# A change to a kernel

A Trainium2 kernel in raw Bass. Each change is traced through the code before it is run; then its result is given, and at the end why.

## The inputs

From the reference program:

~~~python
D_MODEL = 1024
BATCH = 1
SEQ = 256
DEPTH = 1
DEC_BATCH = 1
DEC_SEQ = 32
PAST_LEN = 256
CHUNK = 64
Q_BLOCK = 128
ATT_WIDTH = D_MODEL // 2
HEAD_DIM = 64
N_HEADS = ATT_WIDTH // HEAD_DIM
IDX_HEADS = 8
IDX_DIM = 64
TOPK_MAX = 256
POOL_WIDTH = D_MODEL - ATT_WIDTH
POOL_WINDOWS = (2, 4, 8, 16)
POOL_GROUPS = 4
POOL_GROUP_WIDTH = POOL_WIDTH // POOL_GROUPS
POOL_PAST = 15
N_EXPERTS = 32
TOP_K = 4
D_FF = D_MODEL
SWIGLU_LIMIT = 7.0
SWIGLU_ALPHA = 1.702
LN_EPS = 1e-5
DEEPNORM_ALPHA = (2 * DEPTH) ** 0.25
DEEPNORM_BETA = (8 * DEPTH) ** -0.25
Q_OFF = 0
K_OFF = Q_OFF + N_HEADS * HEAD_DIM
V_OFF = K_OFF + HEAD_DIM
QI_OFF = V_OFF + HEAD_DIM
KI_OFF = QI_OFF + IDX_HEADS * IDX_DIM
WI_OFF = KI_OFF + IDX_DIM
U_OFF = WI_OFF + IDX_HEADS
IN_COLS = U_OFF + POOL_WIDTH
kernel_name = "hymba_dsa_pool_moe_deepnorm_stream"
_drawn_inputs = setup_inputs
def setup_inputs(seed: int = 0) -> dict:
    key = jax.random.key(seed)
    ks = jax.random.split(key, 24)
    f32 = jnp.float32
    nrm = lambda k, shape: jax.random.normal(k, shape, f32)
    w_in = nrm(ks[7], (DEPTH, D_MODEL, IN_COLS)) * D_MODEL ** -0.5
    w_in = w_in.at[:, :, V_OFF:QI_OFF].multiply(DEEPNORM_BETA)
    return {
        'x_prompt': nrm(ks[0], (BATCH, SEQ, D_MODEL)),
        'x_sample': nrm(ks[1], (DEC_BATCH, DEC_SEQ, D_MODEL)),
        'cache_k': nrm(ks[2], (DEPTH, DEC_BATCH, PAST_LEN, HEAD_DIM)),
        'cache_v': nrm(ks[3], (DEPTH, DEC_BATCH, PAST_LEN, HEAD_DIM)),
        'cache_kidx': nrm(ks[4], (DEPTH, DEC_BATCH, PAST_LEN, IDX_DIM)),
        'state_pool': nrm(ks[5], (DEPTH, DEC_BATCH, POOL_PAST, POOL_WIDTH)),
        'ln0_g': 1.0 + 0.02 * nrm(ks[6], (D_MODEL,)),
        'ln0_b': 0.02 * nrm(ks[8], (D_MODEL,)),
        'w_in': w_in,
        'w_o': nrm(ks[9], (DEPTH, D_MODEL, D_MODEL)) * (D_MODEL ** -0.5) * DEEPNORM_BETA,
        'pool_w': nrm(ks[10], (DEPTH, POOL_GROUPS, POOL_GROUP_WIDTH, POOL_GROUP_WIDTH)) * POOL_GROUP_WIDTH ** -0.5,
        'pool_scale': 1.0 + 0.02 * nrm(ks[11], (DEPTH, POOL_WIDTH)),
        'ln1_g': 1.0 + 0.02 * nrm(ks[12], (DEPTH, D_MODEL)),
        'ln1_b': 0.02 * nrm(ks[13], (DEPTH, D_MODEL)),
        'w_router': nrm(ks[14], (DEPTH, D_MODEL, N_EXPERTS)) * D_MODEL ** -0.5,
        'b_router': 0.01 * nrm(ks[15], (DEPTH, N_EXPERTS)),
        'w1': nrm(ks[16], (DEPTH, N_EXPERTS, D_MODEL, 2 * D_FF)) * D_MODEL ** -0.5,
        'b1': 0.01 * nrm(ks[17], (DEPTH, N_EXPERTS, 2 * D_FF)),
        'w2': nrm(ks[18], (DEPTH, N_EXPERTS, D_FF, D_MODEL)) * (D_FF ** -0.5) * DEEPNORM_BETA,
        'b2': 0.01 * nrm(ks[19], (DEPTH, N_EXPERTS, D_MODEL)),
        'ln2_g': 1.0 + 0.02 * nrm(ks[20], (DEPTH, D_MODEL)),
        'ln2_b': 0.02 * nrm(ks[21], (DEPTH, D_MODEL)),
    }
def setup_inputs(seed=0):
    import zlib
    import numpy as np
    out = dict(_drawn_inputs(seed))
    spreads = {}
    factors = {'pool_scale': 3.45,
     'b_router': 3.426,
     'b1': 8.0,
     'b2': 8.0,
     'ln2_g': 2.946,
     'ln2_b': 2.749}
    for name, (base, spread) in spreads.items():
        noise = np.random.default_rng([zlib.crc32(name.encode()), seed]).standard_normal(out[name].shape)
        drawn = base * np.exp(spread * noise) if base else spread * noise
        out[name] = __import__('jax').numpy.asarray(drawn.astype(out[name].dtype))
    for name, factor in factors.items():
        out[name] = (out[name] * factor).astype(out[name].dtype)
    return out
~~~

## The kernel

This version passes the check below. Parts that the changes do not touch are left out, as marked.

~~~python
from contextlib import ExitStack
import concourse.bass as bass
from concourse import mybir
F32 = mybir.dt.float32
F32R = mybir.dt.float32r
BF16 = mybir.dt.bfloat16
I32 = mybir.dt.int32
ALU = mybir.AluOpType
ACT = mybir.ActivationFunctionType
AX = mybir.AxisListType.X
P = 128
CHUNK = 64
HEAD_DIM = 64
N_HEADS = 8
POOL_PAST = 15
WINDOWS = (2, 4, 8, 16)
TOP_K = 4
LIMIT = 7.0
SWIGLU_ALPHA = 1.702
LN_EPS = 1e-5
RESIDUAL = 2.0 ** 0.25
HIDDEN_KEY = -1.0e30
TAKEN = -3.0e38
ROUND = 8388608.0
BLK = 64
def encoder_kernel(nc, ins, outs):
# ... lines 27 to 30 left out
    S, D = x_prompt.shape[1:]
    TS = x_sample.shape[1]
    PAST = cache_k.shape[2]
    NE = w_router.shape[2]
    F = w2.shape[2]
    IN = w_in.shape[2]
    KT = D // P
    TOK = S + TS
    NT = 3
    TOKP = NT * P
    tiles = [(0, P, P), (P, P, 2 * P), (S, TS, PAST + TS)]
    topk = [min(256, S // 4)] * 2 + [min(256, (PAST + TS) // 4)]
    assert (S, TS, D, F, PAST, KT) == (2 * P, 32, 1024, 1024, 2 * P, 8)
    K_OFF = N_HEADS * HEAD_DIM
    QI_OFF = K_OFF + 2 * HEAD_DIM
    KI_OFF = QI_OFF + N_HEADS * HEAD_DIM
    U_OFF = KI_OFF + HEAD_DIM + N_HEADS
    KW = HEAD_DIM + N_HEADS
    LAST_BLK = -(-TOK // BLK)
    MAXM = TOK * TOP_K // BLK + 2
    MAXP = NE + MAXM
    SLOT = 2 * 2 * F
    NSLOT = 6
    WIDE_PAIR = 4
    MIX_W = D * TS // P
    UW = POOL_PAST + S + POOL_PAST + TS
    U_S = POOL_PAST + S
    with ExitStack() as ctx:
        def sb(name, shape, dt=F32):
            return ctx.enter_context(nc.sbuf_tensor(name, shape, dt))
        def sem(name):
            return ctx.enter_context(nc.semaphore(name))
# ... lines 63 to 74 left out
        before = sb("before", [P, P], BF16)
# ... lines 76 to 79 left out
        gate_cols = sb("gate_cols", [P, 3])
        ln0T = sb("ln0T", [P, 2, KT])
        shift = sb("shift", [P, NT])
        stats = sb("stats", [P, NT, 2, 6])
# ... lines 84 to 104 left out
        BP = KT * D + NT * D
# ... lines 106 to 114 left out
        def carve(base, n):
            at = used[0]
            used[0] += n
            return base[:, at:at + n]
        uext = carve(late, 4 * UW).rearrange("p (g n) -> p g n", g=4)
        attT = carve(late, 4 * TOK).rearrange("p (k t) -> p k t", k=4)
        lnb = carve(late, 2 * D).rearrange("p (i n) -> p i n", i=2)
        assert used[0] >= SLOT
        tokT = carve(late, KT * TOK).rearrange("p (k t) -> p k t", k=KT)
        w_router_sb = carve(late, KT * NE).rearrange("p (k n) -> p k n", k=KT)
        w_idx, row_max, neg_max, row_sum, row_inv, max8 = (
# ... lines 126 to 129 left out
        spare = ring[:, 2:6, :].rearrange("p s n -> p (s n)")
        qiT = carve(spare, 4 * TOK).rearrange("p (i t) -> p i t", i=4)
        kiT2 = carve(spare, S + PAST + TS)
        kvT = carve(spare, TOK)
        kwT = carve(spare, TOK)
        relu_sb = carve(spare, 4 * 288).rearrange("p (b h n) -> p b h n", b=2, h=2)
        cache_rows = carve(spare, 2 * P).rearrange("p (c d) -> p c d", c=2)
# ... lines 137 to 141 left out
        assert used[0] == 2 * SLOT
        qT = carve(spare, 4 * TOK).rearrange("p (i t) -> p i t", i=4)
        kT2 = carve(spare, S + PAST + TS)
        probsT = carve(spare, 2 * 8 * P)
        bias_round = probsT.bitcast(BF16)[0:2 * NE, 0:3 * F]
        head_of = carve(spare, N_HEADS * HEAD_DIM)[0:N_HEADS, :]
        cache_vr = carve(spare, 2 * HEAD_DIM).rearrange("p (c d) -> p c d", c=2)
        diffT = carve(spare, 4 * TOK).rearrange("p (g t) -> p g t", g=4)
        rcount = carve(spare, 4 * 16).rearrange("p (g n) -> p g n", g=4)
        probs = carve(spare, 8 * 288)
# ... lines 152 to 168 left out
        ps = ctx.enter_context(nc.psum_tensor("ps", [P, 8, 512], F32))
# ... lines 170 to 188 left out
        result = [sem(f"result{t}") for t in range(NT)]
        tokT_sb_v = sem("tokT_sb_v")
        ln_in = [sem(f"ln_in{i}") for i in range(3)]
        w_in_in = [sem(f"w_in_in{i}") for i in range(3)]
# ... lines 193 to 207 left out
        ln_done = sem("ln_done")
        tokT_ps = sem("tokT_ps")
        tokT_sb = sem("tokT_sb")
        proj_ps = sem("proj_ps")
# ... lines 212 to 293 left out
        def col(e):
            return slice(e, e + 1) if isinstance(e, int) else bass.ds(e, 1)
        def expert_of(engine, p):
            engine.wait_ge(passes_ready, 1)
            return engine.value_load(passes[0:1, col(p)], min_val=0, max_val=NE - 1)
        def offset_of(engine, p):
            return engine.value_load(passes[0:1, col(p + MAXP)], min_val=0, max_val=LAST_BLK * BLK)
        def last_wide(engine):
            engine.wait_ge(count_ready, 1)
            return engine.value_load(passes[0:1, 2 * MAXP:2 * MAXP + 1], min_val=NE // 2 - 2, max_val=MAXP // 2 - 2)
        def last_pass(engine):
            return 2 * last_wide(engine) + 3
# ... lines 306 to 321 left out
        def w1_part(e, s):
            return w1_v[e, s // 2, :, s % 2 * SLOT:(s % 2 + 1) * SLOT]
        def feature(k):
            return slice(k // 4 * 512 + k % 4, (k // 4 + 1) * 512, 4)
        def spot(k):
            return k % 4 * 2 + k // 4
        def quads(w, q):
            return w.rearrange("p (m c) -> p m c", c=4)[:, :, 2 * q:2 * q + 2]
        def proj_bank(i):
            return 4 + (i % 3 if i < 10 else i % 2)
        scored = [(t, pair) for pair in range(4) for t in range(2)] + [(2, pair) for pair in range(4)]
        def share_ps(t):
            return ps[:, 6, 0:4 * tiles[t][1]]
        def qk_bank(h):
            return ps[:, h % 3, :]
        block = ctx.enter_context(nc.Block())
        @block.sync
        def _(sp):
            for t in range(2):
                sp.dma_start(rows[:, t, :], x_views[0][:, t, :]).then_inc(x_in[t], 16)
            sp.wait_ge(zero_rows, 1)
            sp.dma_start(rows[0:TS, 2, :], x_views[1]).then_inc(x_in[2], 16)
            sp.dma_start(ln0T[:, 0, :], ln0_g.rearrange("(p j) -> p j", j=KT)).then_inc(ln0T_in, 16)
            sp.dma_start(ln0T[:, 1, :], ln0_b.rearrange("(p j) -> p j", j=KT)).then_inc(ln0T_in, 16)
            w_in_v = w_in[0].rearrange("(p j) n -> p j n", j=KT)
            for i, (a, b) in enumerate(chunks):
# ... lines 348 to 379 left out
            for off, dram in ((0, k_sample), (HEAD_DIM, v_sample), (P, kidx_sample)):
                sp.dma_start(dram[0, 0], kv_rows[0:TS, 2, off:off + HEAD_DIM]).then_inc(rows_out, 16)
            sp.wait_ge(proj_ps, 10)
            sp.dma_start(w_o_sb, w_o[0].rearrange("(k p) n -> p k n", p=P)).then_inc(w_o_in, 16)
# ... lines 384 to 402 left out
            def first_half(i, e, odd, wide):
                base, ready, free = (late[:, :], w_in_odd, odd_free) if odd else \
                    (ring[:, 0:2, :].rearrange("p s n -> p (s n)"), w_in_slot, slot_free)
                if wide:
                    sp.wait_ge(free[0], i + 1)
                    sp.wait_ge(free[1], i + 1)
                    sp.dma_start(base, w1_v[col(e), 0].rearrange("e p n -> p (e n)")).then_inc(ready[0], 16)
                    return
                for s in range(2):
                    sp.wait_ge(free[s], i + 1)
                    sp.dma_start(base[:, s * SLOT:(s + 1) * SLOT], w1_part(col(e), s).rearrange("e p n -> p (e n)"))\
                        .then_inc(ready[s], 16)
            def rest(p, e, wide):
                for s in (2, 4) if wide else (2, 3, 4, 5):
                    if wide:
                        src = w1_v[col(e), 1] if s == 2 else w2_whole[col(e)]
                        dst = ring[:, s:s + 2, :]
                        sp.wait_ge(slot_free[s + 1], p)
                    else:
                        src = w1_part(col(e), s) if s < 4 else w2_v[col(e), s - 4]
                        dst = ring[:, s, :]
                    sp.wait_ge(slot_free[s], p)
                    sp.dma_start(dst, src.rearrange("e p n -> p (e n)")).then_inc(w_in_slot[s], 16)
            def in_order_of_release(i):
                even = expert_of(sp, 2 * i + 2)
                first_half(i, even, False, False)
                rest(2 * i + 1, expert_of(sp, 2 * i + 1), False)
                first_half(i, expert_of(sp, 2 * i + 3), True, False)
                rest(2 * i + 2, even, False)
            def in_order_of_use(i, wide):
                rest(2 * i + 1, expert_of(sp, 2 * i + 1), wide)
                even = expert_of(sp, 2 * i + 2)
                first_half(i, even, False, wide)
                rest(2 * i + 2, even, wide)
                first_half(i, expert_of(sp, 2 * i + 3), True, wide)
# ... lines 438 to 482 left out
                                  .broadcast_to([N_HEADS, N_HEADS, HEAD_DIM])).then_inc(const_ready, 1)
            pool.wait_ge(proj_sb, len(order))
            pool.wait_ge(stateT_sb, 1)
            pool.wait_ge(proj_ps, len(order))
            src, dst, step = uext, sums_a, 0
            for level in range(4):
                back = 1 << level
                a = 2 * back - 1
                nc.gpsimd.tensor_tensor(dst[:, level:4, a:UW], src[:, level:4, a:UW],
                                        src[:, level:4, a - back:UW - back], ALU.add).then_inc(pool_step, 1)
                step += 1
                pool.wait_ge(pool_step, step)
                src, dst = dst, (sums_b if dst is sums_a else sums_a)
            pool.wait_ge(bias_left, 1)
            pool.wait_ge(proj_ps, len(order))
            nc.gpsimd.tensor_copy(bias_parts, bias_f).then_inc(bias_ready, 1)
            pool.wait_ge(ln_in[2], 32)
            with pool.Fori(WIDE_PAIR, last_wide(pool)) as i:
                for first, p in ((w_in_slot, 2 * i + 1), (w_in_odd, 2 * i + 2)):
                    for s in (2, 4):
                        pool.wait_ge(w_in_slot[s], 16 * (p + 1))
                        pool.sem_inc(w_in_slot[s + 1], 16)
                    pool.wait_ge(first[0], 16 * (i + 2))
                    pool.sem_inc(first[1], 16)
            pool.wait_ge(scaled, 1)
            nc.gpsimd.tensor_tensor(out_acc[:, 0, :], out_acc[:, 0, :], ln2[:, 1, :], ALU.add).then_inc(result[0], 1)
        @block.tensor
        def _(pe):
            mm = nc.tensor.matmul
            tr = nc.tensor.transpose
            def rows_to_tokT(ready):
                for t, (t0, n, _) in enumerate(tiles):
                    if t >= 1:
                        keep_warm(3)
                    pe.wait_ge(normed, t + 1)
                    for j in range(KT):
                        last = tr(ps[:, t * 2 + j // 4 if t < 2 else 4, (j % 4) * P:(j % 4) * P + n] if t < 2 else
                                  ps[:, 4, j * TS:(j + 1) * TS],
                                  rows[0:n, t, j:D:KT], ident[0:n, 0:n])
                        if t < 2 and j % 4 == 3:
                            last.then_inc(ready, 1)
                    if t == 2:
                        last.then_inc(ready, 1)
            def keep_warm(n, bank=7):
                for _ in range(n):
                    mm(ps[:, bank, 0:P], ident[:, :], ident[:, :], start=True, stop=True)
            pe.wait_ge(ident_ready, 1)
            keep_warm(12)
            rows_to_tokT(tokT_ps)
            def project(i):
                c0, w = order[i]
                chunk = chunk_of[i]
                c0 -= chunks[chunk][0]
                pe.wait_ge(w_in_in[chunk], 16)
                if i == 0:
                    pe.wait_ge(tokT_sb_v, 4)
                    pe.wait_ge(tokT_sb, 1)
                if i >= 3:
                    pe.wait_ge(proj_sb, max(k for k in range(i) if proj_bank(k) == proj_bank(i)) + 1)
                for j in range(KT):
                    last = mm(ps[0:w, proj_bank(i), 0:TOK], w_in_sb[chunk][:, j, c0:c0 + w], tokT[:, j, :],
                              start=(j == 0), stop=(j == KT - 1))
                last.then_inc(proj_ps, 1)
            keep_warm(12)
            def turn_heads():
                pe.wait_ge(proj_sb, 1)
                for t, (t0, n, _) in enumerate(tiles):
                    last = tr(ps[0:n, 7, t * KW:(t + 1) * KW], kwT[0:KW, t0:t0 + n], ident[0:KW, 0:KW])
                last.then_inc(kvrow_ps, 1)
            def turn_kv():
                pe.wait_ge(proj_sb, 6)
                pe.wait_ge(kvrow_sb, 2)
                for t, (t0, n, _) in enumerate(tiles):
                    last = tr(ps[0:n, 7, t * P:(t + 1) * P], kvT[:, t0:t0 + n], ident[:, :])
                last.then_inc(kvrow_ps, 1)
            def turn_cache():
                pe.wait_ge(cache_in, 48)
                pe.wait_ge(kvrow_sb, 4)
                for c in range(2):
                    last = tr(ps[:, 7, c * P:(c + 1) * P], cache_rows[:, c, :], ident[:, :])
                last.then_inc(cacheT_ps, 1)
# ... lines 564 to 596 left out
            def logits_of(t):
                t0, n, nk = tiles[t]
                k0 = 0 if t < 2 else S
                for h in range(N_HEADS):
                    done = N_HEADS * t + h
                    if h >= 3:
                        pe.wait_ge(qk_used, done - 2)
                    elif h == 0 and t >= 1:
                        pe.wait_ge(qk_used, done)
                    r = slice(h % 2 * HEAD_DIM, (h % 2 + 1) * HEAD_DIM)
                    mm(qk_bank(h)[0:n, 0:nk], qT[r, h // 2, t0:t0 + n], kT2[r, k0:k0 + nk],
                       start=True, stop=True).then_inc(qk_ps, 1)
            pe_groups = [0]
            def attend(t):
# ... lines 611 to 615 left out
                for c in range(nl):
                    lw = min(P, nk - c * P)
                    for hg in range(2):
# ... lines 619 to 626 left out
                        pe_groups[0] += 1
                keep_warm(3, bank=2)
                pe.wait_ge(probsT_sb, pe_groups[0])
                pe.wait_ge(inv_ready, t + 1)
# ... lines 631 to 649 left out
            def mix(t, ks, start, stop):
                t0, n, _ = tiles[t]
                w = 512 if t < 2 else MIX_W
                for k in ks:
                    for part in range(D // w):
                        dst = ps[0:n, 4 * t + part, :] if t < 2 else ps[part * TS:(part + 1) * TS, 2, 0:w]
                        mixed = attT if k < 4 else tokT
                        last = mm(dst, mixed[:, k, t0:t0 + n], w_o_sb[:, k, part * w:(part + 1) * w],
                                  start=(start and k == ks[0]), stop=(stop and k == ks[-1]))
                if stop:
                    last.then_inc(wo_ps, 1)
# ... lines 661 to 688 left out
            pe.wait_ge(pool_diff, 1)
            pe.wait_ge(lastu_sb, 1)
            for g in range(4):
                if g >= 2:
                    pe.wait_ge(poolT_sb, g - 1)
                mm(ps[:, 4 + g % 2, 0:TOK], pool_w_sb[:, g, :], diffT[:, g, :],
                   start=True, stop=True).then_inc(poolmm_ps, 1)
            pe.wait_ge(poolT_sb, 4)
            mix(0, pool_ks, False, True)
            attend(2)
            mix(1, pool_ks, True, False)
            pe.wait_ge(att_ready, 2)
            mix(1, att_ks, False, True)
            def rows_to_ps(t, banks):
                _, n, _ = tiles[t]
                pe.wait_ge(ln_done, NT + t + 1)
                for j in range(KT):
                    dst = ps[:, banks[j // 4], (j % 4) * P:(j % 4) * P + n] if t < 2 \
                        else ps[:, banks[0], j * n:(j + 1) * n]
                    last = tr(dst, rows[0:n, t, j:D:KT], ident[0:n, 0:n])
                    if t < 2 and j % 4 == 3:
                        last.then_inc(h1T_ps, 1)
                if t == 2:
                    last.then_inc(h1T_ps, 1)
            def route(t, copies):
                t0, n, _ = tiles[t]
                pe.wait_ge(h1T_sb, copies)
                for j in range(KT):
                    last = mm(ps[0:n, t // 2, t * NE:(t + 1) * NE], tokT[:, j, t0:t0 + n], w_router_sb[:, j, :],
                              start=(j == 0), stop=(j == KT - 1))
                return last
            pe.wait_ge(share_sb, NT)
            rows_to_ps(0, (6, 7))
            mix(2, pool_ks, True, False)
            pe.wait_ge(att_ready, 3)
            mix(2, att_ks, False, True)
            route(0, 2)
            keep_warm(4)
            rows_to_ps(1, (4, 5))
            keep_warm(4)
            route(1, 4).then_inc(router_ps, 1)
            keep_warm(4)
            rows_to_ps(2, (3,))
            keep_warm(4)
            pe.wait_ge(const_ready, 9)
            pe.wait_ge(gates_ready, 1)
            for t in range(2):
                for u in range(t + 1):
                    last = mm(ps[:, 4, t * NE:(t + 1) * NE], ones_b[:, :] if u < t else before[:, :],
                              chosen_b[:, u, :], start=(u == 0), stop=(u == t))
            last.then_inc(prefix_ps, 1)
            route(2, 5).then_inc(router_ps, 1)
            keep_warm(3)
            pe.wait_ge(pick_first, 1)
            def gather_first(t, stop):
                for g in range(2):
                    last = mm(ps[g * BLK:(g + 1) * BLK, 2, :], pick0[:, t, 0, :], rows[:, t, g * 512:(g + 1) * 512],
                              start=(t == 0), stop=stop)
                return last
            gather_first(0, False)
            gather_first(1, False)
            pe.wait_ge(gates_ready, 2)
            for u in range(NT):
                mm(ps[:, 5, 0:NE], before[:, :] if u == 2 else ones_b[:, :], chosen_b[:, u, :],
                   start=(u == 0), stop=(u == 2))
            for u in range(NT):
                total = mm(ps[:, 5, NE:2 * NE], ones_b[:, :], chosen_b[:, u, :],
                           start=(u == 0), stop=(u == 2))
            total.then_inc(prefix_ps, 1)
            keep_warm(4)
            pe.wait_ge(pick_ready, 1)
            gather_first(2, True).then_inc(x_first, 1)
            keep_warm(2)
            def gather_rows(one, ready, want, done, e):
                pe.wait_ge(ready, want)
                for t in range(NT):
                    for part in range(3):
                        for g in range(2):
                            last = mm(ps[g * BLK:(g + 1) * BLK, 2, :], one[:, t, 0, :],
                                      rows_b[:, t, part, g * 512:(g + 1) * 512],
                                      start=(t == 0 and part == 0), stop=(t == NT - 1 and part == 2))
                last.then_inc(done, 1)
            def turn_x(ready, want, done):
                pe.wait_ge(ready, want)
                for c in range(4):
                    last = tr(ps[:, 2, c * P:(c + 1) * P], gx[:, c:512:4], ident[:, :])
                last.then_inc(done, 1)
            def half_of(w, c, g):
                return w[:, c * F:(c + 1) * F].rearrange("p (m g q) -> p m g q", g=2, q=4)[:, :, g, :]
# ... lines 778 to 801 left out
            def turn_h():
                for c in range(4):
                    last = tr(ps_hT[:, c * P:(c + 1) * P], h_sb[:, c:512:4], ident[:, :])
                return last
# ... lines 806 to 820 left out
            def turn_half(q):
                pe.wait_ge(half_h, q + 1)
                for c in (2 * q, 2 * q + 1):
                    last = tr(ps[:, 7, c * P:(c + 1) * P], h_sb[:, c:512:4], ident[:, :])
                last.then_inc(half_turned, 1)
            def down_half(q, h):
                pe.wait_ge(half_hT, q + 1)
                for c in (2 * q, 2 * q + 1):
                    for g in range(2):
                        last = mm(ps_y[g * BLK:(g + 1) * BLK, :], hT[:, c, h, :],
                                  w2_t[:, h, c, g * 512:(g + 1) * 512],
                                  start=False, stop=(q == 1 and h == 1 and c == 3))
                return last
            def turn_pick(src, dst, gates_of, done):
                for t in range(NT):
                    mm(dst[:, t * P:(t + 1) * P], src[:, t].rearrange("p h s -> p (h s)"), ident_b[:, :],
                       start=True, stop=True)
                for t in range(NT):
                    last = mm(dst[:, TOKP:TOKP + 3], src[:, t].rearrange("p h s -> p (h s)"),
                              gate_b[:, :, t, gates_of], start=(t == 0), stop=(t == NT - 1))
                last.then_inc(done, 1)
            def combine(t, done, dst=ps_c):
                for g in range(2):
                    last = mm(dst[:, g, :], giveT[:, t * P:(t + 1) * P], y_sb[:, g * 512:(g + 1) * 512],
                              start=True, stop=True)
                last.then_inc(done, 1)
# ... lines 847 to 853 left out
            def expert(e, i, odd, last=False):
                pe.wait_ge(sel_ready, e + 1)
                up_products(xT, e, i, odd)
                if last:
# ... lines 858 to 860 left out
                    combine(2, comb_done[2], dst=ps_sum[2])
                    keep_warm(2, bank=4)
                    pe.wait_ge(last_give, 1)
                    turn_half(0)
                    keep_warm(3, bank=4)
                    for g in range(2):
                        a = 2 * F + g * 512
# ... lines 868 to 906 left out
            def start_sum(t, e):
                n = tiles[t][1]
                for u in ((0,), (2, 1), ())[t]:
                    pe.wait_ge(acc_done[u], e + 1)
                for g in range(2):
                    mm(ps_sum[t][0:n, g, :], ident[0:n, 0:n], out_acc[0:n, t, g * 512:(g + 1) * 512],
                       start=True, stop=False)
            def add_last(t):
                n = tiles[t][1]
                for g in range(2):
                    r = slice(g * BLK, (g + 1) * BLK)
                    last = mm(ps_sum[t][0:n, g, :], last_giveT[r, t * P:t * P + n], last_y[r, :], start=False, stop=True)
                last.then_inc(sum_ps[t], 1)
            expert(2 * end_wide + 3, end_wide + 1, True, last=True)
        @block.scalar
        def _(act):
            copy = nc.scalar.copy
            def sqrt_of(base, ts=range(NT)):
                for t in ts:
                    n = tiles[t][1]
                    act.wait_ge(var_ready, base + t + 1)
                    nc.scalar.activation(std[0:n, t:t + 1], veps[0:n, t:t + 1], ACT.Sqrt).then_inc(std_ready, 1)
            def tokT_copies(src, done, banks, parts=range(5)):
                for i in parts:
                    act.wait_ge(src, i + 1)
                    if i < 4:
                        t, q = i // 2, i % 2
                        copy(tokT[:, 4 * q:4 * q + 4, t * P:(t + 1) * P],
                             ps[:, banks[i], :].rearrange("p (j t) -> p j t", j=4)).then_inc(done, 1)
                    else:
                        copy(tokT[:, :, S:TOK],
                             ps[:, banks[i], 0:KT * TS].rearrange("p (j t) -> p j t", j=KT)).then_inc(done, 1)
            for t, (_, n, _) in enumerate(tiles):
                sqrt_of(0, (t,))
                act.wait_ge(norm_ready, t + 1)
                nc.scalar.activation(rows[0:n, t, :], rows[0:n, t, :], ACT.Identity, scale=rstd[0:n, t:t + 1],
                                     bias=shift[0:n, t:t + 1]).then_inc(normed, 1)
            act.wait_ge(ln0T_in, 32)
            act.wait_ge(tokT_ps, 5)
            for j in range(KT):
                last = nc.scalar.activation(tokT[:, j, S:TOK], ps[:, 4, j * TS:(j + 1) * TS], ACT.Identity,
                                            scale=ln0T[:, 0, j:j + 1], bias=ln0T[:, 1, j:j + 1])
            last.then_inc(tokT_sb, 1)
            def take(i):
                c0, w = order[i]
                bank = ps[:, proj_bank(i), :]
                act.wait_ge(proj_ps, i + 1)
                if i in (0, 5):
                    lo, raw = (kiT2, kwT) if i == 0 else (kT2, kvT)
                    for half in range(2):
                        r = slice(half * HEAD_DIM, (half + 1) * HEAD_DIM)
                        copy(lo[r, 0:S], bank[0:HEAD_DIM, 0:S])
                        copy(lo[r, S + PAST:S + PAST + TS], bank[0:HEAD_DIM, S:TOK])
                    copy(raw[0:w, :], bank[0:w, 0:TOK]).then_inc(proj_sb, 1)
                elif i < 5:
                    copy(qiT[:, i - 1, :], bank[:, 0:TOK]).then_inc(proj_sb, 1)
                elif i < 10:
                    copy(qT[:, i - 6, :], bank[:, 0:TOK]).then_inc(proj_sb, 1)
                else:
                    g = i - 10
                    copy(uext[:, g, POOL_PAST:U_S], bank[:, 0:S])
                    copy(uext[:, g, U_S + POOL_PAST:UW], bank[:, S:TOK]).then_inc(proj_sb, 1)
            def heads_rows():
                act.wait_ge(kvrow_ps, 1)
                copy(kv_rows[:, 0:2, P:P + KW], ps[:, 7, 0:2 * KW].rearrange("p (t n) -> p t n", t=2)).then_inc(kvrow_sb, 1)
                copy(kv_rows[0:TS, 2, P:P + KW], ps[0:TS, 7, 2 * KW:3 * KW]).then_inc(kvrow_sb, 1)
            def kv_rows_copies():
                act.wait_ge(kvrow_ps, 2)
                copy(kv_rows[:, 0:2, 0:P], ps[:, 7, 0:2 * P].rearrange("p (t n) -> p t n", t=2)).then_inc(kvrow_sb, 1)
                copy(kv_rows[0:TS, 2, 0:P], ps[0:TS, 7, 2 * P:3 * P]).then_inc(kvrow_sb, 1)
            def cache_copies():
                act.wait_ge(cacheT_ps, 1)
                for half in range(2):
                    r = slice(half * HEAD_DIM, (half + 1) * HEAD_DIM)
                    copy(kT2[r, S:S + PAST], ps[0:HEAD_DIM, 7, 0:PAST])
                    last = copy(kiT2[r, S:S + PAST], ps[HEAD_DIM:P, 7, 0:PAST])
                last.then_inc(cacheT_sb, 1)
            def relu_of(i):
                t, _ = scored[i]
                _, n, nk = tiles[t]
                act.wait_ge(idx_ps, i + 1)
                if i >= 2:
                    act.wait_ge(idx_used, i - 1)
                b = i % 2
                nc.scalar.activation(relu_sb[0:n, b, :, 0:nk], ps[0:n, 2 * b:2 * b + 2, 0:nk],
                                     ACT.Relu).then_inc(idx_relu, 1)
# ... lines 993 to 1010 left out
            def exp_of(t):
                _, n, nk = tiles[t]
                act.wait_ge(max_ready, t + 1)
                for h in range(N_HEADS):
                    p = probs[0:n, h * nk:(h + 1) * nk]
                    last = nc.scalar.activation(p, p, ACT.Exp, bias=neg_max[0:n, t, h:h + 1],
                                                accum_out=row_sum[0:n, t, h:h + 1])
                last.then_inc(exp_done, 1)
            def probsT_copies(t):
                _, n, nk = tiles[t]
                if t >= 1:
                    act.wait_ge(pv_ps, t)
                for c in range(-(-nk // P)):
                    lw = min(P, nk - c * P)
                    for hg in range(2):
                        act.wait_ge(probsT_ps, groups[0] + 1)
                        at = (c * N_HEADS + 4 * hg) * n
                        copy(probsT[0:lw, at:at + 4 * n], ps[0:lw, 6 + groups[0] % 2, 0:4 * n])\
                            .then_inc(probsT_sb, 1)
                        groups[0] += 1
            def invT_copy(t):
                n = tiles[t][1]
                act.wait_ge(invT_ps, t + 1)
                copy(invT[:, 0:n], ps[0:N_HEADS, 7, 0:n]).then_inc(invT_sb, 1)
                act.wait_ge(share_done, t + 1)
                copy(probs[:, 0:4 * n], share_ps(t)[:, 0:4 * n]).then_inc(share_sb, 1)
# ... lines 1037 to 1063 left out
            def gated_high(done):
                for g in range(2):
                    r = slice(g * BLK, (g + 1) * BLK)
                    nc.scalar.activation(y_sb[0:BLK, g * 512:(g + 1) * 512], ps_y[r, :], ACT.Copy,
                                         scale=gcol[r, :]).then_inc(done, 1)
            act.wait_ge(x_first, 1)
            copy(gx, ps[:, 2, :]).then_inc(x_first_sb, 1)
# ... lines 1071 to 1081 left out
            def expert(e, last=False):
                if last:
# ... lines 1084 to 1088 left out
                    for q in range(2):
                        act.wait_ge(half_gate, q + 1)
                        nc.scalar.activation(quads(sig_sb, q), quads(g_sb, q), ACT.Sigmoid,
                                             scale=SWIGLU_ALPHA).then_inc(half_sig, 1)
                        act.wait_ge(half_turned, q + 1)
                        copy(hT[:, 2 * q:2 * q + 2],
# ... lines 1095 to 1098 left out
                    act.wait_ge(slot_free[5], e + 1)
                    nc.scalar.activation(last_y[0:BLK, :], ps_y[0:BLK, :], ACT.Copy, scale=gcol[0:BLK, :]).then_inc(y_act, 1)
                    return
                act.wait_ge(gate_ready, e + 1)
                nc.scalar.activation(sig_sb, g_sb, ACT.Sigmoid, scale=SWIGLU_ALPHA).then_inc(sig_ready, 1)
                act.wait_ge(x_rows, e + 1)
                act.wait_ge(sig_ready, e + 1)
# ... lines 1106 to 1124 left out
            act.wait_ge(centred, 1)
            nc.scalar.activation(out_acc[:, 0, :], out_acc[:, 0, :], ACT.Copy, scale=rstd[:, 0:1]).then_inc(scaled, 1)
            sqrt_of(2 * NT, (1,))
            act.wait_ge(norm_ready, NT + 2)
            act.wait_ge(centred, 2)
            nc.scalar.activation(ps_sum[1], out_acc[:, 1, :].rearrange("p (g n) -> p g n", g=2), ACT.Copy,
                                 scale=rstd[:, 1:2]).then_inc(scaled, 1)
            sqrt_of(2 * NT, (2,))
            act.wait_ge(result[0], 1)
            act.dma_start(y_prompt[0, 0:P, :], out_acc[:, 0, :]).then_inc(final_out, 16)
            act.wait_ge(result[2], 1)
            act.dma_start(y_sample[0], out_acc[0:TS, 2, :]).then_inc(final_out, 16)
            act.wait_ge(final_out, 48)
        @block.vector
        def _(dve):
            v = nc.vector
            step = [0]
            def link(ins):
                step[0] += 1
                ins.then_inc(dve_step, 1)
                dve.wait_ge(dve_step, step[0])
            def layer_norm(t, n, src, base):
                for q in range(2):
                    ins = v.bn_stats(stats[0:n, t, q, :], src[:, q * 512:(q + 1) * 512])
                link(ins)
                link(v.bn_aggr(moments[0:n, t, :], stats[0:n, t, :, :]))
                v.tensor_scalar(veps[0:n, t:t + 1], moments[0:n, t, 1:2], LN_EPS, None, ALU.add).then_inc(var_ready, 1)
                link(v.scalar_tensor_tensor(src, src, moments[0:n, t, 0:1], lnb[0:n, 0, :], ALU.subtract, ALU.mult))
                dve.wait_ge(std_ready, base + t + 1)
                link(v.reciprocal(rstd[0:n, t:t + 1], std[0:n, t:t + 1]))
                v.scalar_tensor_tensor(src, src, rstd[0:n, t:t + 1], lnb[0:n, 1, :], ALU.mult, ALU.add)\
                    .then_inc(ln_done, 1)
            def variance(t, n, src):
                for q in range(2):
                    ins = v.bn_stats(stats[0:n, t, q, :], src[:, q * 512:(q + 1) * 512])
                link(ins)
                link(v.bn_aggr(moments[0:n, t, :], stats[0:n, t, :, :]))
                v.tensor_scalar(veps[0:n, t:t + 1], moments[0:n, t, 1:2], LN_EPS, None, ALU.add).then_inc(var_ready, 1)
            def factors(t, n, base):
                dve.wait_ge(std_ready, base + t + 1)
                link(v.reciprocal(rstd[0:n, t:t + 1], std[0:n, t:t + 1]))
                v.scalar_tensor_tensor(shift[0:n, t:t + 1], moments[0:n, t, 0:1], -1.0, rstd[0:n, t:t + 1],
                                       ALU.mult, ALU.mult).then_inc(norm_ready, 1)
            for t, (_, n, _) in enumerate(tiles):
                dve.wait_ge(x_in[t], 16)
                variance(t, n, rows[0:n, t, :])
                factors(t, n, 0)
            dve.wait_ge(ln0T_in, 32)
            for i in range(4):
                dve.wait_ge(tokT_ps, i + 1)
                t, q = i // 2, i % 2
                for j in range(4 * q, 4 * q + 4):
                    ins = v.tensor_scalar(tokT[:, j, t * P:(t + 1) * P], ps[:, i, (j % 4) * P:(j % 4 + 1) * P],
                                          ln0T[:, 0, j:j + 1], ln0T[:, 1, j:j + 1], ALU.mult, ALU.add)
                ins.then_inc(tokT_sb_v, 1)
            dve.wait_ge(const_ready, 9)
            for g, w in enumerate(WINDOWS):
                ins = v.tensor_scalar(rcount[:, g, :], rcount[:, g, :], float(w), None, ALU.min)
            link(ins)
            link(v.reciprocal(rcount[:, :, :], rcount[:, :, :]))
            dve.wait_ge(bias_in, 6 * 16)
            for part in (1, 2):
                r = slice(0, (3 - part) * NE)
                link(v.tensor_copy(bias_round[r, :], bias_f[r, :]))
                ins = v.tensor_tensor(bias_f[r, :], bias_f[r, :], bias_round[r, :], ALU.subtract)
                if part == 1:
                    link(ins)
            ins.then_inc(bias_left, 1)
            dve.wait_ge(kvrow_sb, 2)
            for t, (_, n, _) in enumerate(tiles):
                ins = v.tensor_scalar(w_idx[0:n, t, :], kv_rows[0:n, t, P + HEAD_DIM:P + KW],
                                      N_HEADS ** -0.5 * HEAD_DIM ** -0.5, None, ALU.mult)
            link(ins)
            def index_scores(i):
                t, pair = scored[i]
                _, n, nk = tiles[t]
                sc = score[0:n, t, 0:nk]
                dve.wait_ge(idx_relu, i + 1)
                for half in range(2):
                    r, w = relu_sb[0:n, i % 2, half, 0:nk], w_idx[0:n, t, 2 * pair + half:2 * pair + half + 1]
                    if pair == 0 and half == 0:
                        link(v.tensor_scalar(sc, r, w, None, ALU.mult))
                    elif half == 0:
                        link(v.scalar_tensor_tensor(sc, r, w, sc, ALU.mult, ALU.add))
                    else:
                        v.scalar_tensor_tensor(sc, r, w, sc, ALU.mult, ALU.add).then_inc(idx_used, 1)
                        dve.wait_ge(idx_used, i + 1)
            def hide_late_keys(t):
                _, n, nk = tiles[t]
                link(v.memset(score[0:CHUNK, t, nk - CHUNK:nk], HIDDEN_KEY))
            def scale_rows(t):
                n = tiles[t][1]
                dve.wait_ge(ln_in[0], 32)
                dve.wait_ge(normed, NT)
                dve.wait_ge(tokT_ps, 5)
                link(v.tensor_tensor(rows[0:n, t, :], rows[0:n, t, :], lnb[0:n, 0, :], ALU.mult))
                v.tensor_tensor(rows[0:n, t, :], rows[0:n, t, :], lnb[0:n, 1, :], ALU.add).then_inc(ln_done, 1)
            def keep_top(t):
                _, n, nk = tiles[t]
                sc = score[0:n, t, 0:nk]
                assert topk[t] % 8 == 0
                for _ in range(topk[t] // 8):
                    link(v.max(max8[0:n, t, :], sc))
                    link(v.match_replace(sc, max8[0:n, t, :], sc, TAKEN))
                link(v.tensor_scalar(sc, sc, TAKEN / 2, HIDDEN_KEY, ALU.is_gt, ALU.mult))
            def mask_logits(t):
# ... lines 1231 to 1234 left out
                for h in range(N_HEADS):
                    dve.wait_ge(qk_ps, N_HEADS * t + h + 1)
                    v.tensor_tensor_reduce(
                        out=probs[0:n, h * nk:(h + 1) * nk], in0=qk_bank(h)[0:n, 0:nk],
                        in1=score[0:n, t, 0:nk], scale=HEAD_DIM ** -0.5, scalar=TAKEN, op0=ALU.add, op1=ALU.max,
                        accum_out=row_max[0:n, t, h:h + 1]).then_inc(qk_used, 1)
                dve.wait_ge(qk_used, N_HEADS * (t + 1))
                v.tensor_scalar(neg_max[0:n, t, :], row_max[0:n, t, :], -1.0, None, ALU.mult).then_inc(max_ready, 1)
            def inverse(t):
                _, n, _ = tiles[t]
                dve.wait_ge(exp_done, t + 1)
                v.reciprocal(row_inv[0:n, t, :], row_sum[0:n, t, :]).then_inc(inv_ready, 1)
            def normalise(t):
                t0, n, _ = tiles[t]
                dve.wait_ge(pv_ps, t + 1)
                dve.wait_ge(share_sb, t + 1)
                v.tensor_tensor(attT[:, :, t0:t0 + n], ps[:, 3, 0:4 * n].rearrange("p (k n) -> p k n", n=n),
                                probs[:, 0:4 * n].rearrange("p (k n) -> p k n", n=n),
                                ALU.mult).then_inc(att_ready, 1)
# ... lines 1254 to 1274 left out
            for g, w in enumerate(WINDOWS):
# ... lines 1276 to 1280 left out
                v.scalar_tensor_tensor(diffT[:, g, 16:S], s[:, g, POOL_PAST + 16:U_S], 1.0 / w,
                                       uext[:, g, POOL_PAST + 16:U_S], ALU.mult, ALU.subtract)
                ins = v.scalar_tensor_tensor(diffT[:, g, S:TOK], s[:, g, U_S + POOL_PAST:UW], 1.0 / w,
                                             uext[:, g, U_S + POOL_PAST:UW], ALU.mult, ALU.subtract)
            ins.then_inc(pool_diff, 1)
            for g in range(4):
                dve.wait_ge(poolmm_ps, g + 1)
                v.tensor_scalar(tokT[:, 4 + g, :], ps[:, 4 + g % 2, 0:TOK], pool_scale_sb[:, g:g + 1], None,
                                ALU.mult).then_inc(poolT_sb, 1)
            def ln1(t):
# ... lines 1291 to 1296 left out
                else:
                    for part in range(P // TS):
                        r = rows[0:TS, 2, part * MIX_W:(part + 1) * MIX_W]
                        ins = v.scalar_tensor_tensor(r, r, RESIDUAL, ps[part * TS:(part + 1) * TS, 2, 0:MIX_W],
                                                     ALU.mult, ALU.add)
                    link(ins)
# ... lines 1303 to 1332 left out
            def put(tl, n_tl, earlier):
                link(v.scalar_tensor_tensor(place[:, tl, 0:NE], earlier.rearrange("p (t e) -> p t e", t=n_tl), 1.0,
                                            chosen[:, tl, :], ALU.add, ALU.mult))
                link(v.tensor_scalar(place[:, tl, 0:NE], place[:, tl, 0:NE], -1.0, None, ALU.add))
            first_slots = iota_slot[:, 0:BLK]
            def one_hot(dst, at, slots, n_tiles=NT):
                return v.tensor_tensor(dst,
                                       slots.unsqueeze(1).unsqueeze(1).broadcast_to([P, n_tiles, 2, BLK]),
                                       at.unsqueeze(3).broadcast_to([P, n_tiles, 2, BLK]), ALU.is_equal)
            def select(e):
                v.tensor_copy(sel[:, :], same_exp[:, e].broadcast_to([3 * NE, BLK])).then_inc(sel_ready, 1)
# ... lines 1344 to 1347 left out
            one_hot(pick0[:, 0:2], place[:, 0:2, 0:1], first_slots, 2).then_inc(pick_first, 1)
            choose((2,), TS)
            dve.wait_ge(gates_ready, 2)
            dve.wait_ge(prefix_ps, 2)
# ... lines 1352 to 1397 left out
            def gated_low(e):
                for g in range(2):
                    r = slice(g * BLK, (g + 1) * BLK)
                    dve.wait_ge(y_high, 2 * e + 1 + g)
                    ins = v.scalar_tensor_tensor(y_sb[BLK:P, g * 512:(g + 1) * 512], ps_y[r, :], gcol[r, :],
                                                 y_sb[0:BLK, g * 512:(g + 1) * 512].bitcast(F32),
                                                 ALU.mult, ALU.subtract)
                ins.then_inc(y_ready, 1)
            def swiglu(gu, gate, sig, up, prod, want, h_out):
                dve.wait_ge(gu, want)
                v.tensor_scalar(g_sb, ps_gu[:, 0, :], LIMIT, None, ALU.min).then_inc(gate, 1)
                v.tensor_scalar(u_sb, ps_gu[:, 1, :], LIMIT, -LIMIT, ALU.min, ALU.max).then_inc(up, 1)
                dve.wait_ge(gate, want)
                dve.wait_ge(up, want)
                v.scalar_tensor_tensor(u_sb, u_sb, 1.0, g_sb, ALU.add, ALU.mult).then_inc(prod, 1)
                dve.wait_ge(prod, want)
                dve.wait_ge(sig, want)
                v.tensor_tensor(h_sb, u_sb, sig_sb, ALU.mult).then_inc(h_out, 1)
            def swiglu_half(q, e):
                g_q, u_q = quads(g_sb, q), quads(u_sb, q)
                dve.wait_ge(slot_free[3], e + 1)
                v.tensor_scalar(g_q, quads(ps_gu[:, 0, :], q), LIMIT, None, ALU.min).then_inc(half_gate, 1)
                v.tensor_scalar(u_q, quads(ps_gu[:, 1, :], q), LIMIT, -LIMIT, ALU.min, ALU.max).then_inc(half_up, 1)
                dve.wait_ge(half_gate, q + 1)
                dve.wait_ge(half_up, q + 1)
                v.scalar_tensor_tensor(u_q, u_q, 1.0, g_q, ALU.add, ALU.mult).then_inc(half_prod, 1)
                dve.wait_ge(half_prod, q + 1)
                dve.wait_ge(half_sig, q + 1)
                v.tensor_tensor(quads(h_sb, q), u_q, quads(sig_sb, q), ALU.mult).then_inc(half_h, 1)
            def accumulate(t, comb, want, done, src=ps_c):
                _, n, _ = tiles[t]
                dve.wait_ge(comb, want)
                acc = out_acc[0:n, t, :].rearrange("p (h n) -> p h n", h=2)
                v.tensor_tensor(acc, acc, src[0:n, :, :], ALU.add).then_inc(done, 1)
# ... lines 1432 to 1458 left out
            def halves(at):
                return at.rearrange("p (g n) -> p g n", g=2)
            def statistics(t):
                n = tiles[t][1]
                dve.wait_ge(sum_ps[t], 1)
                for q in range(2):
                    ins = v.bn_stats(stats[0:n, t, q, :], ps_sum[t][0:n, q, :])
                link(ins)
                link(v.bn_aggr(moments[0:n, t, :], stats[0:n, t, :, :]))
                v.tensor_scalar(veps[0:n, t:t + 1], moments[0:n, t, 1:2], LN_EPS, None, ALU.add).then_inc(var_ready, 1)
            def centre(t):
                n = tiles[t][1]
                v.scalar_tensor_tensor(halves(out_acc[0:n, t, :]), ps_sum[t][0:n], moments[0:n, t, 0:1],
                                       halves(ln2[0:n, 0, :]), ALU.subtract, ALU.mult).then_inc(centred, 1)
                dve.wait_ge(std_ready, 2 * NT + t + 1)
                v.reciprocal(rstd[0:n, t:t + 1], std[0:n, t:t + 1]).then_inc(norm_ready, 1)
# ... lines 1475 to 1481 left out
            centre(2)
            row = out_acc[0:TS, 2, :]
            dve.wait_ge(centred, 3)
            dve.wait_ge(norm_ready, NT + 3)
            v.scalar_tensor_tensor(row, row, rstd[0:TS, 2:3], ln2[0:TS, 1, :], ALU.mult, ALU.add).then_inc(result[2], 1)
_INS = ['x_prompt', 'x_sample', 'cache_k', 'cache_v', 'cache_kidx', 'state_pool', 'ln0_g', 'ln0_b', 'w_in', 'w_o',
        'pool_w', 'pool_scale', 'ln1_g', 'ln1_b', 'w_router', 'b_router', 'w1', 'b1', 'w2', 'b2', 'ln2_g', 'ln2_b']
_OUTS = [(1, 256, 1024), (1, 32, 1024), (1, 1, 256, 64), (1, 1, 256, 64), (1, 1, 256, 64), (1, 1, 15, 512),
         (1, 1, 32, 64), (1, 1, 32, 64), (1, 1, 32, 64), (1, 1, 15, 512)]
def kernel(**inputs):
# ... lines 1492 to 1496 left out
    arrays, ins, outs = {}, [], []
    for name in _INS:
        a = _np.ascontiguousarray(inputs[name])
        arrays[f"in_{name}_dram"] = a
        ins.append(nc.dram_tensor(f"in_{name}_dram", a.shape, _mybir.dt.from_np(a.dtype), kind="ExternalInput").ap())
    for i, shape in enumerate(_OUTS):
        outs.append(nc.dram_tensor(f"out_{i}_dram", shape, _mybir.dt.float32, kind="ExternalOutput").ap())
# ... lines 1504 to 1507 left out
~~~

## The check

Each version is built for the chip and then run in the instruction-level simulator with its race detector on. The run must end, and the outputs must be finite and agree with the reference within bounds. A version can fail by a data race, a semaphore race, a deadlock, NaN or inf, wrong values, a read of memory that it has not written, or a refusal by the build. The simulator fills memory that was never written with NaN and refuses most reads of bytes that still belong to an earlier tile. The race detector takes semaphore waits and drains, with what follows from them, as order. Queue order serves between TensorE's matmuls and transposes, except in the row-tile case below; on another engine it does not order a compute instruction's write after an earlier compute instruction's read, whatever the distance. It also counts as data races, when nothing orders them, two engines on one PSUM bank and 32-partition quadrant, reads included; two matmuls from different row tiles of one tiling mode into one bank and quadrant; and two Pool instructions in which different Q7 cores both read or both write the same 16 partitions, the cores being counted from each operand's start partition. A wait on an engine's compute instruction covers its earlier compute instructions. Most reads of SBUF or PSUM bytes last written under another tensor's name are refused, padding included.

## Change 1, to the kernel above

~~~diff
--- before.py
+++ after.py
@@ -517,7 +517,7 @@
                     pe.wait_ge(normed, t + 1)
                     for j in range(KT):
                         last = tr(ps[:, t * 2 + j // 4 if t < 2 else 4, (j % 4) * P:(j % 4) * P + n] if t < 2 else
-                                  ps[:, 4, j * TS:(j + 1) * TS],
+                                  ps[:, 4 + j // 5, j * TS:(j + 1) * TS],
                                   rows[0:n, t, j:D:KT], ident[0:n, 0:n])
                         if t < 2 and j % 4 == 3:
                             last.then_inc(ready, 1)
@@ -723,7 +723,6 @@
             pe.wait_ge(att_ready, 3)
             mix(2, att_ks, False, True)
             route(0, 2)
-            keep_warm(4)
             rows_to_ps(1, (4, 5))
             keep_warm(4)
             route(1, 4).then_inc(router_ps, 1)
@@ -942,8 +941,12 @@
                 nc.scalar.activation(rows[0:n, t, :], rows[0:n, t, :], ACT.Identity, scale=rstd[0:n, t:t + 1],
                                      bias=shift[0:n, t:t + 1]).then_inc(normed, 1)
             act.wait_ge(ln0T_in, 32)
+            act.wait_ge(tokT_ps, 4)
+            for j in range(4, KT):
+                nc.scalar.activation(tokT[:, j, P:S], ps[:, 3, (j - 4) * P:(j - 3) * P], ACT.Identity,
+                                     scale=ln0T[:, 0, j:j + 1], bias=ln0T[:, 1, j:j + 1])
             act.wait_ge(tokT_ps, 5)
-            for j in range(KT):
+            for j in range(5):
                 last = nc.scalar.activation(tokT[:, j, S:TOK], ps[:, 4, j * TS:(j + 1) * TS], ACT.Identity,
                                             scale=ln0T[:, 0, j:j + 1], bias=ln0T[:, 1, j:j + 1])
             last.then_inc(tokT_sb, 1)
@@ -1170,13 +1173,18 @@
                 variance(t, n, rows[0:n, t, :])
                 factors(t, n, 0)
             dve.wait_ge(ln0T_in, 32)
-            for i in range(4):
+            for i in range(3):
                 dve.wait_ge(tokT_ps, i + 1)
                 t, q = i // 2, i % 2
                 for j in range(4 * q, 4 * q + 4):
                     ins = v.tensor_scalar(tokT[:, j, t * P:(t + 1) * P], ps[:, i, (j % 4) * P:(j % 4 + 1) * P],
                                           ln0T[:, 0, j:j + 1], ln0T[:, 1, j:j + 1], ALU.mult, ALU.add)
                 ins.then_inc(tokT_sb_v, 1)
+            dve.wait_ge(tokT_ps, 5)
+            for j in range(5, KT):
+                ins = v.tensor_scalar(tokT[:, j, S:TOK], ps[:, 5, j * TS:(j + 1) * TS],
+                                      ln0T[:, 0, j:j + 1], ln0T[:, 1, j:j + 1], ALU.mult, ALU.add)
+            ins.then_inc(tokT_sb_v, 1)
             dve.wait_ge(const_ready, 9)
             for g, w in enumerate(WINDOWS):
                 ins = v.tensor_scalar(rcount[:, g, :], rcount[:, g, :], float(w), None, ALU.min)
~~~

### Trace

1. Hunks in order.
- PE `rows_to_tokT`: the third tile's transposes for j = 5..7 move from PSUM bank 4 to bank 5, same columns.
- PE: one `keep_warm(4)` (bank 7) goes, between `route(0, 2)` and `rows_to_ps(1, (4, 5))`.
- ACT: a new wait `tokT_ps >= 4`, then four activations from bank 3 into `tokT[:, 4:8, P:S]`; the bank 4 loop shrinks to j = 0..4.
- DVE: the bank loop shrinks to i = 0..2; a new wait `tokT_ps >= 5`, then three `tensor_scalar` from bank 5 into `tokT[:, 5:8, S:TOK]`, the last incrementing `tokT_sb_v`.

2. PE writes, t = 0: `t * 2 + j // 4` gives bank 0 for j = 0..3 and bank 1 for j = 4..7, with increments at j = 3 and j = 7 (`tokT_ps` 1, 2). t = 1: banks 2 and 3 (`tokT_ps` 3, 4). t = 2: TS = 32, j = 0..4 go to bank 4 columns 0..159, and j = 5, 6, 7 go to bank 5 columns 160..191, 192..223, 224..255. The conditional still picks the second expression for t = 2. Columns stay under 512 and each output is [128, 32]. The increment follows j = 7, after all eight, and TensorE completes in program order, so 5 covers both banks.

3. Do the readers match those addresses? ACT for j = 4 reads `ps[:, 3, 0:128]`, and for j = 7 `ps[:, 3, 384:512]`. The writer put j = 7 of t = 1 at bank 3, `(7 % 4) * P` = 384. Match. ACT for j = 4 of the sample reads bank 4, 128:160; DVE for j = 5 reads bank 5, 160:192, and for j = 7 224:256. Each uses `ln0T` column j, the feature order of `rows[0:n, t, j:D:KT]`. Match again.

4. Is all of `tokT` filled? Columns 0..127: DVE i = 0 (j 0..3) and i = 1 (j 4..7). Columns 128..255: DVE i = 2 (j 0..3), ACT (j 4..7). Columns 256..287: ACT j 0..4, DVE j 5..7. Every cell is written once, and the engines' regions are disjoint, so neither a hole nor a write-write overlap exists there.

5. Does the consumer wait for all of it? `project(0)` has `pe.wait_ge(tokT_sb_v, 4)` and `pe.wait_ge(tokT_sb, 1)`. DVE increments `tokT_sb_v` at i = 0, 1, 2 and once after j = 7: total 4, still. ACT's one increment is on j = 4 of the sample loop; a wait on that instruction covers the four earlier bank 3 activations, issued before it on the same engine. Both sums hold. All increments of `tokT_sb_v` come from DVE alone, so the value 4 has one meaning.

6. PSUM collisions while the turn is running: after `tokT_ps` 4, ACT reads bank 3 while PE may write banks 4 and 5 and `keep_warm(3)` writes bank 7. DVE reads 0, 1, 2. After 5, ACT reads bank 4 and DVE bank 5. Could ACT read bank 3 while DVE also does? DVE no longer has i = 3. No bank is shared between two engines at once.

7. Reuse of bank 5: `proj_bank(1)` = 5. Does `project(1)` overwrite it before DVE has read? `project(1)` itself has only the `w_in_in` wait, but PE passed `tokT_sb_v >= 4` in `project(0)`, and the fourth increment sits on the last bank 5 read. `proj_bank(0)` = 4 is held by `tokT_sb`. The `keep_warm(12)` before it writes bank 7. Part of the call order between is left out, though every `project(i)` reads `tokT`, and `i == 0` carries the waits. Bank 3's next visible writers (scores, `pv`) come from products of projected data, so they are behind the same `tokT_sb` wait.

8. Row tiles: the third tile's transposes have K = 32 at partition 0, all one row tile, into banks 4 and 5. A K = 128 matmul into bank 5 comes only after the semaphore round trip of step 7. No different row tiles meet.

9. Cycle check. DVE now waits for 5 before going on. That needs `normed` 3, from ACT's first loop, which needs `norm_ready` 3 and `var_ready` 3; DVE has already issued those in the `variance`/`factors` loop. PE before the fifth increment waits only on `ident_ready` and `normed`. ACT's wait for 4 comes after its own three `normed` increments. Nothing loops. `ln0T_in` needs 32 from two DMAs of 16, and both engines wait for it before reading `ln0T`.

10. Operands. ACT `Identity` from PSUM with [P, 1] scale and bias is the form the old loop used, and out is the same `tokT`. DVE `tensor_scalar` has one PSUM tensor input and two SBUF pointer scalars, within the one-PSUM-input limit. The Trainium skill's ScalarE page gives ACTIVATE as `func(scale * in + bias)`, the same affine as mult then add up to rounding. Values therefore move by at most an fp32 rounding.

11. A later writer of these `tokT` cells: DVE's `poolT` writes `tokT[:, 4 + g, :]`, now over cells ACT wrote in P:S. DVE waits `poolmm_ps`, after PE passed `tokT_sb`. Reads by the projections are before `poolmm_ps` in PE order too. `scale_rows` rewrites `rows` after `dve.wait_ge(tokT_ps, 5)`, unaltered, and the third tile's transposes still all precede 5.

12. The removed `keep_warm(4)` carries no wait and no increment. It wrote bank 7, columns 0..127, after `route(0, 2)` had waited for `h1T_sb` 2. What needs those bytes? `rows_to_ps(1, (4, 5))` starts with `ln_done >= NT + 2` and writes banks 4 and 5; the following `keep_warm(4)` still writes bank 7, after the same `h1T_sb` wait. PE order places `mix(2, ...)`, `route(0, 2)` and the transposes as before, and their own waits remain. Bank 7's bits end as before, being set by the remaining warmers with `start=True`. It was timing only.

13. Could rounding flip a choice? Index scores feed a top-k and the router a top-4; changes of about 1e-7 in the normalised input could swap a near tie. This is a possibility, not a traced fault: the affine is the same, and these cells merely change engine.

14. Weighing: counts, banks, coverage and waits all agree. The riskiest new access is DVE's read of bank 5 against `project(1)`, closed by `pe.wait_ge(tokT_sb_v, 4)` with the fourth increment placed on that read. The forecast is a pass, with a small remainder for left-out lines and for near ties.

Verdict before the run: it passes the check (chance of passing: 91 in 100).

### Result

The version passed the check. It also gave the right result on a Trainium2 chip.

## Why change 1 passed

A near version failed with a data race:

~~~text
PsumBankConflict: PSUM bank conflict (core 0): Activation READ(ps) and the earlier DVE READ(ps) both use PSUM bank 4, partitions 0-31, and nothing orders them: the earlier instruction is DVE instruction #33 and engine Activation is only synchronized with DVE instructions through #18.
[cut]
~~~

From that version to this one:

~~~diff
--- before.py
+++ after.py
@@ -518,5 +518,5 @@
                     for j in range(KT):
                         last = tr(ps[:, t * 2 + j // 4 if t < 2 else 4, (j % 4) * P:(j % 4) * P + n] if t < 2 else
-                                  ps[:, 4, j * TS:(j + 1) * TS],
+                                  ps[:, 4 + j // 5, j * TS:(j + 1) * TS],
                                   rows[0:n, t, j:D:KT], ident[0:n, 0:n])
                         if t < 2 and j % 4 == 3:
@@ -1183,5 +1183,5 @@
             dve.wait_ge(tokT_ps, 5)
             for j in range(5, KT):
-                ins = v.tensor_scalar(tokT[:, j, S:TOK], ps[:, 4, j * TS:(j + 1) * TS],
+                ins = v.tensor_scalar(tokT[:, j, S:TOK], ps[:, 5, j * TS:(j + 1) * TS],
                                       ln0T[:, 0, j:j + 1], ln0T[:, 1, j:j + 1], ALU.mult, ALU.add)
             ins.then_inc(tokT_sb_v, 1)
~~~

The easiest break is the shared evacuation of the third tile. After `tokT_ps` reaches 5, ACT and DVE both run with nothing ordering one against the other: ACT turns j = 0..4 and DVE j = 5..7.

The line that keeps them apart is `ps[:, 4 + j // 5, j * TS:(j + 1) * TS]`. It puts j = 0..4 in bank 4 and j = 5..7 in bank 5, and DVE reads `ps[:, 5, ...]`.

In the near version every j went to bank 4 and DVE read `ps[:, 4, ...]`. The message names that pair of engines: Activation READ and DVE READ, bank 4, partitions 0-31, with Activation synchronized to DVE only through #18 while the read is #33. Disjoint columns did not help. The deciding rule is in the Trainium skill's PSUM page, and the message applies it: two engines may not touch one bank and 32-partition quadrant at once, reads against reads included. That page reports wrong data from such collisions on trn2; no chip run of the near version is shown.

The rest holds by count. `tokT_sb_v` still reaches 4 (three banks plus the bank 5 loop), and `project(0)` waits for it and for `tokT_sb`, so `project(1)`, which writes bank 5, comes after DVE's last read. In the passing kernel before the change, ACT alone read bank 4 at this point.

The trace in hindsight. The forecast was right. Step 6 decided it: bank 4 for ACT and bank 5 for DVE after `tokT_ps` 5, with steps 2 and 3 matching writer to reader and step 7 guarding bank 5's reuse. Recounted: `tokT_sb_v` 3 + 1 = 4, sample columns 160 to 255 in bank 5. The near tie left open in step 13 is settled for these inputs by the check and by the chip run. Step 7 leaned in part on a call order that is left out; the `i == 0` waits carry it only if `project(0)` is called first.

To carry over. When the evacuation of one PSUM bank is split between ACT and DVE and nothing orders the two, check that each engine's share lies in its own bank or its own 32-partition quadrants, since disjoint columns of one bank and quadrant still collide, even read against read. Then check that the writer, each reader and the semaphore total moved together.
